# A change to a kernel

A Trainium2 kernel in Tile. Each change is traced through the code before it is run; then its result is given, and at the end why.

## The inputs

From the reference program:

~~~python
D_MODEL = 2048
BATCH = 1
SEQ = 256
DEPTH = 1
HEAD_DIM = 64
N_MIXERS = 4
HEADS_PER_MIXER = 8
GROUP_WIDTH = HEADS_PER_MIXER * HEAD_DIM
MIX_WIDTH = N_MIXERS * GROUP_WIDTH
N_HEADS_TOTAL = N_MIXERS * HEADS_PER_MIXER
SCALE = HEAD_DIM ** -0.5
REL_BUCKETS = 32
REL_MAX_DIST = 2048
DILATED_CONFIGS = ((128, 1), (512, 4), (2048, 16))
SWA_WINDOW = 128
SWA_KV_HEADS = 2
MOBA_BLOCK = 256
MOBA_TOPK = 3
NSA_KV_HEADS = 2
NSA_CMP_BLOCK = 32
NSA_CMP_STRIDE = 16
NSA_CMP_HIDDEN = 128
NSA_SLC_BLOCK = 64
NSA_SLC_TOPN = 16
NSA_WINDOW = 512
BAND_BLOCK = 128
QUERY_CHUNK = 64
N_EXPERTS = 16
N_EXPERT_GROUPS = 4
TOPK_GROUPS = 1
TOPK_EXPERTS = 2
D_EXPERT = 512
NORM_EPS = 1e-6
NEG_INF = -1e30
KV_B = SWA_KV_HEADS * HEAD_DIM
KV_D = NSA_KV_HEADS * HEAD_DIM
IN_COLS = sum(IN_SIZES)
kernel_name = "hybrid_parallel_heads_moe"
_drawn_inputs = setup_inputs
def setup_inputs(seed: int = 0) -> dict:
    key = jax.random.key(seed)
    ks = jax.random.split(key, 24)
    f32 = jnp.float32
    def nrm(k, shape, sc):
        return jax.random.normal(k, shape, f32) * sc
    D, E, F = D_MODEL, N_EXPERTS, D_EXPERT
    cin = NSA_CMP_BLOCK * HEAD_DIM
    return {
        "x": nrm(ks[0], (BATCH, SEQ, D), 1.0),
        "c": nrm(ks[1], (BATCH, D), 1.0),
        "rel_bias": nrm(ks[2], (REL_BUCKETS, N_HEADS_TOTAL), 0.5),
        "router_w": nrm(ks[3], (D, E), D ** -0.5),
        "router_bias": nrm(ks[4], (E,), 0.01),
        "norm1_g": 1.0 + nrm(ks[5], (DEPTH, D), 0.02),
        "norm2_g": 1.0 + nrm(ks[6], (DEPTH, D), 0.02),
        "ada_w": nrm(ks[7], (DEPTH, D, 6 * D), 0.3 * D ** -0.5),
        "ada_b": nrm(ks[8], (DEPTH, 6 * D), 0.02),
        "w_in": nrm(ks[9], (DEPTH, D, IN_COLS), D ** -0.5),
        "nsa_pe_k": nrm(ks[10], (DEPTH, NSA_CMP_BLOCK, HEAD_DIM), 0.5),
        "nsa_pe_v": nrm(ks[11], (DEPTH, NSA_CMP_BLOCK, HEAD_DIM), 0.5),
        "nsa_cmp_w1_k": nrm(ks[12], (DEPTH, cin, NSA_CMP_HIDDEN), cin ** -0.5),
        "nsa_cmp_w2_k": nrm(ks[13], (DEPTH, NSA_CMP_HIDDEN, HEAD_DIM), NSA_CMP_HIDDEN ** -0.5),
        "nsa_cmp_w1_v": nrm(ks[14], (DEPTH, cin, NSA_CMP_HIDDEN), cin ** -0.5),
        "nsa_cmp_w2_v": nrm(ks[15], (DEPTH, NSA_CMP_HIDDEN, HEAD_DIM), NSA_CMP_HIDDEN ** -0.5),
        "sinks": nrm(ks[16], (DEPTH, HEADS_PER_MIXER), 0.5),
        "mix_norm_g": 1.0 + nrm(ks[17], (DEPTH, N_MIXERS, GROUP_WIDTH), 0.02),
        "w_out": nrm(ks[18], (DEPTH, MIX_WIDTH, D), MIX_WIDTH ** -0.5),
        "exp_w_gate": nrm(ks[19], (DEPTH, E, D, F), D ** -0.5),
        "exp_w_up": nrm(ks[20], (DEPTH, E, D, F), D ** -0.5),
        "exp_w_down": nrm(ks[21], (DEPTH, E, F, D), F ** -0.5),
        "final_g": 1.0 + nrm(ks[22], (D,), 0.02),
    }
def setup_inputs(seed=0):
    import zlib
    import numpy as np
    out = dict(_drawn_inputs(seed))
    spreads = {}
    factors = {'norm1_g': 8.0,
     'norm2_g': 5.009,
     'nsa_pe_k': 5.829,
     'nsa_cmp_w2_k': 2.691,
     'sinks': 35.458,
     'mix_norm_g': 8.0,
     'final_g': 8.109}
    for name, (base, spread) in spreads.items():
        noise = np.random.default_rng([zlib.crc32(name.encode()), seed]).standard_normal(out[name].shape)
        drawn = base * np.exp(spread * noise) if base else spread * noise
        out[name] = __import__('jax').numpy.asarray(drawn.astype(out[name].dtype))
    for name, factor in factors.items():
        out[name] = (out[name] * factor).astype(out[name].dtype)
    return out
~~~

## The kernel

This version passes the check below. Parts that the changes do not touch are left out, as marked.

~~~python
import math
from contextlib import ExitStack
import ml_dtypes
import numpy as np
import concourse.bass as bass
import concourse.tile as tile
from concourse import mybir
from concourse._compat import with_exitstack
F32 = mybir.dt.float32
F32R = mybir.dt.float32r
BF = mybir.dt.bfloat16
I32 = mybir.dt.int32
# ... lines 13 to 16 left out
D = 2048
S = 256
KC = D // 128
NE = 16
NP = NE // 2
F = 512
CAP = 64
VEC = {(n, h) for n in ("sc2", "sh2", "g2") for h in range(2)}
TAIL = ("g1",)
# ... lines 26 to 28 left out
MIX = {"A": 0, "B": 1, "C": 2, "D": 3}
UNIT = 1024
TCARGS = {"schedule_with_timeline_sim": True}
NEARLY = 5
SIXTH = 6
ATAG = "ada"
RING = 11
LATE = 3
# ... lines 37 to 45 stand in the diff
HIGH = 0
PACE = {"D": 0, "C": 0.65, "A": 0.5, "B": 0.8}
FRONT = -0.1
AHEAD = 5
W1AT = (1, 3)
COMPAT = (3, 4, 4, 5, 6, 7, 7, 8)
GUORDER = [(c, g) for c in range(6) for g in range(2)] + [(6, 0), (7, 0), (6, 1), (7, 1)]
def shape_constants():
# ... lines 54 to 79 left out
    selm = np.zeros((128, 128), np.float32)
    selm[::32, :] = 1.0
# ... lines 82 to 87 left out
    low = np.broadcast_to(np.tril(np.ones((4, 4), np.float32), -1).reshape(1, 16), (128, 16))
    consts = np.concatenate(
        [ident, upper, selm, sel32, ok.reshape(128, 32), cadd.reshape(128, 32), iota, low], axis=1)
    return {"k_line": line, "k_extra": extra, "k_const": np.ascontiguousarray(consts.astype(np.float32))}
class Stream:
# ... lines 93 to 106 left out
    def pump(self):
        while self.free and self.pos < len(self.units):
            key, load = self.units[self.pos]
            self.pos += 1
            if key is None:
# ... lines 112 to 121 left out
    def done(self, key):
        slot = self.live.pop(key)[1]
        slot[3] -= 1
        if not slot[3] and slot[2]:
            self.free.append(tuple(slot[:3]))
# ... lines 127 to 129 left out
    ctx: ExitStack, tc: tile.TileContext,
    x, ada_w, ada_b, w_in, w1k, w1v, w_out, exp_w_gate, exp_w_up, exp_w_down, final_g,
    pack_rows, pack_rows2, pack_cols, k_line, k_extra, k_const, out,
):
    nc = tc.nc
    V, A, P, G = nc.vector, nc.scalar, nc.tensor, nc.gpsimd
    mm = nc.tensor.matmul
# ... lines 137 to 151 stand in the diff
    gateT = exp_w_gate[0].rearrange("e (c p i) f -> p c e (i f)", p=128, i=2)
    upT = exp_w_up[0].rearrange("e (c p i) f -> p c e (i f)", p=128, i=2)
    downT = exp_w_down[0].rearrange("e (f p) n -> p e f n", p=128)
    def ada_units(col, key, n, kn):
        def mk(u):
            return lambda t: nc.sync.dma_start(
                t.rearrange("p (k n) -> p k n", k=kn), adaT[:, kn * u:kn * u + kn, col:col + n])
# ... lines 159 to 164 left out
    wtiles += [("B", "kb", 0, 2048), ("B", "q", 0, 1536), ("B", "q", 1, 1792)]
# ... lines 166 to 212 left out
    acol = {"sh1": 0, "sc1": 2048, "g1": 4096, "sh2": 6144, "sc2": 8192, "g2": 10240}
# ... lines 214 to 222 left out
    for j in range(8):
# ... lines 224 to 227 left out
        if j % 2:
            units.append(win_units(4)[j // 2])
        elif j:
            units.append(win_units(SIXTH)[j // 2 - 1])
    nw = len(wtiles)
    wkeys = [u[0] for i in range(NEARLY, nw) for u in win_units(i)[3 * (i == SIXTH):]]
    blocks = [k for nm in ("sc2", "g1", "sh2", "g2") if nm not in TAIL for k in ada_blocks(nm)]
# ... lines 235 to 238 left out
    for n, key in enumerate(wkeys):
        order.append(("w",) + key)
# ... lines 241 to 243 left out
        while fi < len(akeys) and fi < (f + FRONT * f * (1 - f)) * len(akeys):
            order.append(("a",) + akeys[fi])
            fi += 1
    order += [("a",) + k for k in akeys[fi:]]
    for it in order:
        if it[0] == "w":
            units.append(win_units(it[1][1])[it[2]])
        elif it[0] == "w1":
            units.append(w1_units(it[1], {"k": w1k, "v": w1v}[it[1]])[it[2]])
        else:
            units.append(ada_block(it[1])[it[2]])
# ... lines 255 to 257 left out
    for i in range(32):
        order2.append(("o",) + opieces[i])
        while fi < len(akeys2) and fi < 1.2 * i + AHEAD:
            order2.append(("a",) + akeys2[fi])
            fi += 1
    order2 += [("a",) + k for k in akeys2[fi:]]
    for it in order2:
        units.append(wout_units(it[1])[it[2]] if it[0] == "o" else ada_block(it[1])[it[2]])
# ... lines 266 to 269 left out
    const = ctx.enter_context(tc.tile_pool(name="const", bufs=1, side="left"))
    psum = ctx.enter_context(tc.tile_pool(name="psum", bufs=1, space=PSUM))
    ring1 = ctx.enter_context(tc.tile_pool(name="ring1", bufs=1, side="left", reuse_waits="tile"))
    tp = ctx.enter_context(tc.tile_pool(name="tp", bufs=1, side="left", reuse_waits="tile"))
    attn_ctx = ctx.enter_context(ExitStack())
    attp = attn_ctx.enter_context(tc.tile_pool(name="attp", bufs=1, side="left", reuse_waits="tile"))
    spl_ctx = ctx.enter_context(ExitStack())
    spl = spl_ctx.enter_context(tc.tile_pool(name="spl", bufs=1, side="right", reuse_waits="tile"))
    h_ctx = ctx.enter_context(ExitStack())
    hp = h_ctx.enter_context(tc.tile_pool(name="hp", bufs=1, side="right", reuse_waits="tile"))
    def ps(tag, shape, name=None, dt=F32):
        return psum.tile(shape, dt, name=name or tag, tag=tag, bufs={"mm": 2, "S": 2, "PT": 2}.get(tag, 1))
# ... lines 282 to 284 left out
    ident = const.tile([128, 128], F32, name="ident")
    nc.sync.dma_start(ident, k_const[:, 0:128])
    kc = const.tile([128, 432], F32, name="kc")
# ... lines 288 to 292 left out
    pkc = const.tile([128, 280], F32, name="pkc")
# ... lines 294 to 300 left out
    upper, selm, sel32 = kc[:, 0:128], kc[:, 128:256], kc[:, 256:288]
# ... lines 302 to 310 left out
    ones = const.tile([128, 128], F32, name="ones")
    V.memset(ones, 1.0)
    def small(shape, name, dt=F32, bufs=2):
        return const.tile(shape, dt, name=name, tag=name, bufs=bufs)
    def rsqrt(dst, v, n, newton=True):
        s = small([128, n], f"rs_s{n}")
# ... lines 317 to 320 left out
        r = small([128, n], f"rs_r{n}")
        V.reciprocal(r, s)
        t = small([128, n], f"rs_t{n}")
# ... lines 324 to 327 left out
    rT = const.tile([128, 128], F32, name="rT")
# ... lines 329 to 331 left out
    cT = const.tile([128, 16], F32, name="cT")
    A.activation(cT, pt[:, 0:16], AF.Silu)
    abT, g1n = rT[:, 16:112], rT[:, 112:128]
    cB = const.tile([128, 16, 32], F32, name="cB")
# ... lines 336 to 338 left out
    gT = const.tile([128, 64], F32, name="gT")
# ... lines 340 to 344 left out
    abP = const.tile([128, 3, 16], F32, name="abP")
# ... lines 346 to 351 left out
    permuted(abP[:, 0, :].unsqueeze(2), abT[:, 48:64].unsqueeze(2), 1, "PT")
    permuted(abP[:, 1, :].unsqueeze(2), abT[:, 64:80].unsqueeze(2), 1, "PT")
    permuted(abP[:, 2, :].unsqueeze(2), g2n.unsqueeze(2), 1, "PT")
    nsink = const.tile([128, 8], F32, name="nsink")
# ... lines 356 to 368 left out
    ssx = const.tile([128, 8], F32, name="ssx")
    vx = const.tile([128, 2], F32, name="vx")
    rx = const.tile([128, 2], F32, name="rx")
    rxb = attp.tile([128, 256], F32, name="rxb", tag="rb", bufs=1)
    xT = attp.tile([128, KC, 256], F32, name="xT", tag="oT")
    def norm1():
# ... lines 375 to 377 left out
                A.activation(junk, x0[t][:, 512 * q:512 * q + 512], AF.Square, accum_out=ssx[:, 4 * t + q:4 * t + q + 1])
        V.tensor_reduce(vx, ssx[:].rearrange("p (t q) -> p t q", t=2), AX.X, OP.add)
        V.tensor_scalar(vx, vx, 1.0 / D, EPS, OP.mult, OP.add)
        rsqrt(rx, vx[:], 2)
        pt = ps("S", [128, 256])
        for t in range(2):
            dg = small([128, 128], "dg", bufs=2)
# ... lines 385 to 390 stand in the diff
        bt = Batch()
        for u in us[::-1]:
            w = stream.get((key, u)).rearrange("p (k n) -> p k n", k=kn)
            for kk in range(kn):
                k = kn * u + kk
                j = k % 4
                bt(mm, acc[32 * j:32 * j + 32, :], cB[:, k, :], w[:, kk, :],
                   start=k < 4, stop=k >= KC - 4, tile_position=(0, 32 * j))
        for u in us:
# ... lines 400 to 406 stand in the diff
        w = stream.get((key, u))
        if acc is None:
            acc = const.tile([128, 1024], F32, name="ada_v", tag="ada_v")
            V.tensor_scalar(acc, w, cT[:, 0:1], None, OP.mult)
        else:
            V.scalar_tensor_tensor(acc, w, cT[:, u:u + 1], acc[:], OP.mult, OP.add)
        stream.done((key, u))
        return acc
    def ada_cols(ev, n, dst, off, gain=None, one=None, tag="PT", bias=None):
        pc = ps(tag, [128, n, 32], name="ada_c")
        if bias is None:
            blocks = ev[:, 0:128 * n].rearrange("p (k j i) -> p j k i", j=4, i=32)
            out_ = lambda j: pc[32 * j:32 * j + 32]
        else:
            blocks = ev[:, 0:128 * n].rearrange("p (c j i two) -> p j c two i", j=4, i=32, two=2)
            out_ = lambda j: pc[32 * j:32 * j + 32].rearrange("p (c two) i -> p c two i", two=2)
        for j in range(4):
            mm(out_(j), selm[:, 0:32] if one is None else one, blocks[:, j],
               start=True, stop=True, tile_position=(0, 32 * j))
        V.transpose(ev[:, 0:32 * n], pc[:].rearrange("p k i -> p (k i)"))
        V.tensor_tensor(dst, ev[:, 0:32 * n].rearrange("p (k i) -> p k i", i=32)[:, :, 0],
                        abT[:, off:off + n] if bias is None else bias, OP.add)
        if gain is not None:
            V.tensor_tensor(dst, dst, gain, OP.mult)
    def spread(cols, dst):
        pr = ps("PT", [128, 4, 128], name="ada_r")
        for i in range(4):
            dg = small([128, 128], "dg", bufs=2)
            V.tensor_scalar(dg, ident, cols[:, i:i + 1], None, OP.mult)
            mm(pr[:, i, :], ones[:], dg[:], start=True, stop=True)
        A.copy(dst, pr[:].rearrange("p i n -> p (i n)"))
    A1 = const.tile([128, KC], F32, name="A1")
    B1 = const.tile([128, KC], F32, name="B1")
    A2 = const.tile([128, KC], F32, name="A2")
    B2 = const.tile([128, KC], F32, name="B2")
    g2c = const.tile([128, KC], F32, name="g2c")
    Hh = hp.tile([128, KC, 256], F32R, name="Hh")
    Hl = hp.tile([128, KC, 256], F32R, name="Hl")
    T = {m: (attp if m == "B" else tp).tile([128, 8, 256], F32, name="T" + m, tag="T" + m) for m in "ABCD"}
    def bias_tiles(i):
        pb = ps("S", [128, 16, 32])
        for u in range(16):
            s0 = 255 - (16 * i + u)
            mm(pb[:, u, :], line[:, s0:s0 + 128], tabs[:], start=True, stop=True)
        for m, n in MIX.items():
            o = T[m][:, :, 16 * i:16 * i + 16].rearrange("p h u -> p u h")
            (A.copy if (i + n) % 2 else V.tensor_copy)(o, pb[:, :, 8 * n:8 * n + 8])
    def three(o, wh, wl, hh, hl, first, last, wstat):
# ... lines 455 to 465 stand in the diff
    def bank(tag):
        b = ps(tag, [128, 2, 256], name="acc")
        mm(b[:].rearrange("p c n -> p (c n)"), zero[:, 0:128], zero[:], start=True, stop=False)
        return b
    def halves(w, tag="whi", tag2="wlo", pool=None):
        bufs = 2 if tag == "v" else SPLITS
        with tc.high_priority(offset=HIGH):
# ... lines 473 to 477 left out
    early = [bank(tag) for tag in ("mm", "mm", "PT", "PT", "S", "pv")]
# ... lines 479 to 511 left out
    for j in range(8):
        ev = None
        for u in range(4):
            ev = ada_acc(("sc1", j), [u], ev, 4, 256)
# ... lines 516 to 521 left out
        ada_cols(ev, 2, A1[:, 2 * j:2 * j + 2], 16 + 2 * j, g1n[:, 2 * j:2 * j + 2], tag=ATAG)
        early_split(2 * j)
        ev = None
        for u in range(4):
            ev = ada_acc(("sh1", j), [u], ev, 4, 256)
        bias_tiles(2 * j + 1)
        ada_cols(ev, 2, B1[:, 2 * j:2 * j + 2], 2 * j, tag=ATAG)
# ... lines 529 to 538 left out
        elif j:
# ... lines 540 to 553 left out
    for i, (m, kind, j, col) in enumerate(wtiles):
        if i < NEARLY:
            continue
        if kind == "g":
            pieces.append((i, 0))
# ... lines 559 to 562 left out
        key = (("w", pieces[n][0]), pieces[n][1])
# ... lines 564 to 567 left out
    evacuated = set()
    def piece_mms(n):
        i, u = pieces[n]
        m, kind, j, col = wtiles[i]
        if kind == "g":
            w = stream.get((("w", i), 0))[:, 0:384].rearrange("p (k n) -> p k n", k=KC)
            o = ps("mm", [128, 256], name="gacc")
# ... lines 575 to 581 left out
            G.memset(gs, 0.0)
            for j in range(4):
                A.copy(gs[32 * j:32 * j + 24], o[32 * j:32 * j + 24, :])
            gp = ps("PT", [128, 2, 24], name="gp")
# ... lines 586 to 593 left out
            acc_banks[i] = ps("mm", [128, 2, 256], name="acc")
        opened = None
        for cc in range(2):
            o = acc_banks[i][:, cc, :]
            for kk in range(4):
                k = 4 * u + kk
                last = k == KC - 1 and cc == 1
                first = k == 0 and cc == 0 and i != SIXTH
                if kind == "v":
                    ts = slice(128 * cc, 128 * cc + 128)
                    ins = three(o, hv[:, kk, :], lv[:, kk, :], Hh[:, k, ts], Hl[:, k, ts], first, last, False)
                else:
                    wh = hv[:, kk, 128 * cc:128 * cc + 128]
                    wl = lv[:, kk, 128 * cc:128 * cc + 128]
                    ins = three(o, wh, wl, Hh[:, k, :], Hl[:, k, :], first, last, True)
                if k == 0:
                    if first:
                        opened = ins
                    elif cc == 1 and opened is not None:
                        behind(ins, opened)
        if u == 3:
            evac(i)
    def transposed_v(vT, dst):
        pv = ps("PT", [128, 2, 128], name="vtr")
        for t in range(2):
            P.transpose(pv[:, t, :], vT[:, 128 * t:128 * t + 128], ident)
        V.tensor_copy(dst, pv[:])
    def evac(i):
        m, kind, j, col = wtiles[i]
        evacuated.add((m, kind, j))
# ... lines 624 to 631 left out
        elif kind == "k":
# ... lines 633 to 636 left out
        elif kind == "v":
# ... lines 638 to 641 left out
        elif kind == "kdc":
            for nm, bb in (("k", b[0]), ("v", b[1])):
                q["c" + nm] = attp.tile([128, 256], F32, name="dc" + nm, tag="dc" + nm)
                (A.copy if nm == "k" else V.tensor_copy)(q["c" + nm], bb)
# ... lines 646 to 658 left out
    def compress():
        q = qkv["D"]
        for nm in "kv":
            blk = attp.tile([128, 16, 2, 16], F32, name="blk", tag="blk", bufs=1)
            G.memset(blk, 0.0)
            z = ps("pv", [128, 2, 128], name="z")
# ... lines 665 to 674 left out
            yield
            part = ps("pv", [128, 128], name="part")
# ... lines 677 to 685 left out
            yield
            hid = ps("pv", [128, 2, 16], name="hid")
# ... lines 688 to 690 left out
            yield
            if nm == "k":
                kp = ps("pv", [128, 2, 15], name="kcp")
# ... lines 694 to 696 left out
                G.memset(q["kc"], 0.0)
                for o in range(2):
                    V.tensor_copy(q["kc"][64 * o:64 * o + 64, :, o, :], kp[64 * o:64 * o + 64])
            else:
                vp = ps("pv", [128, 2, 64], name="vcp")
# ... lines 702 to 706 left out
                G.memset(vc, 0.0)
# ... lines 708 to 710 left out
            yield
    def cmp_probs():
# ... lines 713 to 718 left out
        yield
        pc = attp.tile([128, 2, 8, 32], F32, name="pc", tag="blk", bufs=1)
        G.memset(pc, 0.0)
        pv = pc[:, :, :, 0:15]
        bc = lambda ap: ap[:, :, 0:15].unsqueeze(2).broadcast_to([128, 2, 8, 15])
        for t in range(2):
            for v in range(2):
                V.scalar_tensor_tensor(pv[:, t].rearrange("p (m v) n -> p v m n", v=2)[:, v],
# ... lines 727 to 729 left out
        V.tensor_reduce(st, pv, AX.X, OP.max)
        for t in range(2):
            V.tensor_tensor(pv[:, t], pv[:, t], st[:, t].unsqueeze(2).broadcast_to([128, 8, 15]), OP.subtract)
        yield
        for t in range(2):
            A.activation(pv[:, t], pv[:, t], AF.Exp)
            V.tensor_tensor(pv[:, t], pv[:, t], cok[:, t:t + 1, 0:15].broadcast_to([128, 8, 15]), OP.mult)
        V.tensor_reduce(st, pv, AX.X, OP.add)
# ... lines 738 to 740 left out
        for t in range(2):
            V.tensor_tensor(pv[:, t], pv[:, t], st[:, t].unsqueeze(2).broadcast_to([128, 8, 15]), OP.mult)
        yield
        pcT = attp.tile([128, 2, 256], F32, name="pcT")
        pp = ps("pv", [128, 2, 256], name="pcTp")
# ... lines 746 to 751 left out
        yield
    def attention(m):
# ... lines 754 to 756 left out
        if m == "D":
            yield from comp
            yield from cmp_probs()
# ... lines 760 to 773 left out
        def scores(n, bt):
            t, var = items[n]
            sps = [ps("S", [128, 384], name="sp") for _ in range(2)]
            qh = [q["q"][64 * v:64 * v + 64, t, :] for v in range(2)]
            kh = [ktile(t, var, v) for v in range(2)]
            for v in (1, 0):
                bt(mm, sps[v][:, 0:128], qh[v][:, 0:128], kh[v][:, 0:128], start=True, stop=True)
            for v in (1, 0):
                bt(mm, sps[v][:, 128:384], qh[v][:, 128:256], kh[v], start=True, stop=True)
            den2 = small([128, 2, 2], "den", bufs=4)
            es2 = small([128, 2, 2], "es", bufs=4) if m == "B" else None
            probs[n] = (den2, es2)
            for v in range(2):
                sp, h = sps[v], head(t, v)
                Th = T[m][:, h, :]
                pr = attp.tile([128, 384], F32, name="prob", tag="prob", bufs=4)
                mx = small([128, 2], "mx", bufs=4)
                V.tensor_tensor_reduce(out=pr[:, 0:128], in0=sp[:, 0:128], in1=Th[:, 128:256], scale=1.0, scalar=3e38,
                                       op0=OP.add, op1=OP.min, accum_out=mx[:, 0:1])
                V.tensor_tensor_reduce(out=pr[:, 128:384], in0=sp[:, 128:384], in1=Th, scale=1.0, scalar=3e38,
                                       op0=OP.add, op1=OP.min, accum_out=mx[:, 1:2])
                if m == "B":
                    V.tensor_scalar(mx, mx, nsink[:, h:h + 1], None, OP.min)
                den = den2[:, v]
                A.activation(pr[:, 0:128], pr[:, 0:128], AF.Exp, bias=mx[:, 0:1], scale=-1.0, accum_out=den[:, 0:1])
                A.activation(pr[:, 128:384], pr[:, 128:384], AF.Exp, bias=mx[:, 1:2], scale=-1.0, accum_out=den[:, 1:2])
                if m == "B":
                    A.activation(es2[:, v], mx, AF.Exp, bias=sink[:, h:h + 1])
                probs[n, v] = pr
        def normalise(n):
            t, var = items[n]
            den, es = probs.pop(n)
            if es is not None:
                V.tensor_tensor(den, den[:], es[:], OP.add)
            V.reciprocal(den, den[:])
            if m == "D":
                gate = q["g"][:, :, 2 * t:2 * t + 2, var].rearrange("p t v -> p v t")
                V.tensor_tensor(den, den[:], gate, OP.mult)
            for v in range(2):
                pr = probs[n, v]
                A.mul(pr[:, 0:128], pr[:, 0:128], den[:, v, 0:1])
                A.mul(pr[:, 128:384], pr[:, 128:384], den[:, v, 1:2])
        def transp(n, bt):
            for v in range(2):
                pr = probs.pop((n, v))
                pp = ps("PT", [128, 384])
                for b in range(3):
                    bt(P.transpose, pp[:, 128 * b:128 * b + 128], pr[:, 128 * b:128 * b + 128], ident)
                sb = attp.tile([128, 384], F32, name="probT", tag="probT", bufs=4)
                A.copy(sb, pp[:])
                PTs[n, v] = sb
        def values(n, bt):
            t, var = items[n]
            first = var in (0, 1)
            last = var in (0, 2)
            if first:
                opv[t] = ps("pv", [128, 256], name="opv")
            o = opv[t]
            oh = [o[64 * v:64 * v + 64, :] for v in range(2)]
            pT = [PTs.pop((n, v)) for v in range(2)]
            for v in range(2):
                if m == "D" and first:
                    h = head(t, v)
                    bt(mm, oh[v], q["vc"][:, h // 4, h % 4, :], q["pcT"][:, h // 4, :], start=True, stop=False)
            for v in (1, 0):
                bt(mm, oh[v], vtile(t, var, v, 0), pT[v][:, 0:256], start=first and m != "D", stop=False)
            for v in (1, 0):
                bt(mm, oh[v][:, 128:256], vtile(t, var, v, 1), pT[v][:, 256:384], start=False, stop=last)
            if last:
                o = opv.pop(t)
                s = attp.tile([128, 256], F32, name="sq", tag="sq", bufs=2)
                A.activation(s, o[:], AF.Square)
                A.copy(oT[:, 4 * mi + t, :], o[:])
                sq[t] = s
        ssum = attp.tile([128, 256], F32, name="ssum", tag="dck", bufs=1)
        def sums(t):
            if t == 1:
                V.tensor_tensor(ssum, sq[0][:], sq[1][:], OP.add)
# ... lines 852 to 858 stand in the diff
            bt = Batch()
            if n >= 2:
                values(n - 2, bt)
                if items[n - 2][1] in (0, 2):
# ... lines 863 to 869 stand in the diff
                normalise(n)
            yield
        pb = ps("pv", [128, 2], name="ssqp")
        for t in range(2):
            mm(pb[:, t:t + 1], ssum[:, 128 * t:128 * t + 128], ones[:, 0:1], start=True, stop=True)
# ... lines 875 to 880 stand in the diff
            V.tensor_scalar(dg, ident, rb[:, t:t + 1], None, OP.mult)
            mm(rr[:, 128 * t:128 * t + 128], ones[:], dg[:], start=True, stop=True)
        for t in range(4):
            ci = 4 * mi + t
            V.scalar_tensor_tensor(oT[:, ci, :], oT[:, ci, :], gmix[:, ci:ci + 1], rr[:], OP.mult, OP.mult)
        yield
    def run(gen):
        for _ in gen:
            pass
    side = []
    credit = [0.0]
    def step(r):
        credit[0] += r
        while credit[0] >= 1:
            credit[0] -= 1
            while side:
                got = next(side[0], "end")
                if got == "wait":
                    credit[0] = 0
                    return
                if got != "end":
                    break
                side.pop(0)
    acc_of = {}
    def ada_finish(key, ev):
        nm, b, width = key
        n = width // 128
# ... lines 908 to 914 stand in the diff
        one = ones[:, 0:32] if width == 1024 else None
        if nm == "g2":
            ada_cols(ev, n, g2c[:, d], 80 + 4 * b, one=one)
        else:
            dst, bias = (A2, abP[:, 1, d]) if nm == "sc2" else (B2, abP[:, 0, d])
            ada_cols(ev, n, dst[:, d], 0, abP[:, 2, d] if nm == "sc2" else None, one=one, bias=bias)
    late_cols = []
    def ada_item(key, u):
        if key[2] == 1024:
            r = ada_acc_v(key, u, acc_of.get(key))
        elif u % 2 == 0:
# ... lines 926 to 929 left out
        if u == KC * key[2] // UNIT - 1:
            ev = acc_of.pop(key)
            late_cols.append([0, lambda: ada_finish(key, ev)])
    def finish_cols(age):
        for c in late_cols:
            c[0] += 1
        while late_cols and late_cols[0][0] > age:
            late_cols.pop(0)[1]()
# ... lines 938 to 941 left out
    for it in order:
        if it[0] == "w":
# ... lines 944 to 948 left out
            finish_cols(DELAY)
            piece_mms(pn)
            pn += 1
            for _ in range(COMPAT.count(pn)):
                next(comp, None)
            step(PACE[m])
            if u == 3 and wtiles[i][1:3] == ("q", 0) or pn == 1:
                side.append(attention(m))
        elif it[0] == "a":
            ada_item(it[1], it[2])
    finish_cols(0)
    h_ctx.close()
    op_ctx = ctx.enter_context(ExitStack())
    ohl = op_ctx.enter_context(tc.tile_pool(name="ohl", bufs=1, side="right", reuse_waits="tile"))
# ... lines 963 to 969 left out
    while len(side) > 1:
        step(1)
    osp = {}
    def wsplit(ii):
        key = (("o", opieces[ii][0]), opieces[ii][1])
# ... lines 975 to 981 left out
    ss1 = const.tile([128, 2, 5], F32, name="ss1")
    late = wrA = bsb = rt = xt = g1b = fa8 = selb = None
    def attention_done():
        nonlocal late, wrA, bsb, rt, xt, g1b, fa8, selb
        while side:
            step(1)
        osplit("B")
        attn_ctx.close()
        late = ctx.enter_context(tc.tile_pool(name="late", bufs=1, side="left", reuse_waits="tile"))
        xt = late.tile([128, 2, D], F32, name="xt")
        g1b = late.tile([128, 2, 512], F32, name="g1b", tag="y1")
        stream.add_slots(late, [f"s{i}" for i in range(LATE)])
        fa8 = late.tile([8, 512], F32, name="fa8")
        G.dma_start(fa8[0:4], final_g.rearrange("(q n) -> q n", q=4))
        G.dma_start(fa8[4:8], pack_rows[48:64, :].rearrange("(q r) n -> q (r n)", q=4))
        wrA = late.tile([128, KC, 32], F32, name="wrA", tag="sg")
        G.memset(wrA, 0.0)
        wrP = late.tile([128, KC, NE], F32, name="wrP", tag="he")
        permuted(wrP[:], wr, NE, "pv")
        V.tensor_tensor(wrA[:, :, 0:16], wrP[:], A2[:].unsqueeze(2).broadcast_to([128, KC, 16]), OP.mult)
        wb = late.tile([128, KC, 16], F32, name="wb", tag="y2")
# ... lines 1003 to 1019 stand in the diff
        for t in range(2):
            xs = xt[:, t, c0:c0 + w]
            V.tensor_tensor(tms[:, t, 0:w], banks[n, h.start][t], g1b[:, n % 2, h], OP.mult)
            V.tensor_tensor(xs, xs, tms[:, t, 0:w], OP.add)
        for t in range(2):
            i = n + h.start // 256
            A.activation(tms[:, t, 0:w], xt[:, t, c0:c0 + w], AF.Square, accum_out=ss1[:, t, i:i + 1])
    def router_part(n):
        x1T = late.tile([128, 4, 256], F32, name="x1T", tag="y2")
        for kk in range(0, 4, 2):
            px = ps("PT", [128, 2, 256])
            for i in range(2):
                k = 4 * n + kk + i
                for t in range(2):
                    P.transpose(px[:, i, 128 * t:128 * t + 128],
                                xt[:, t, 256 * (k // 2) + i:256 * (k // 2) + 256:2], ident)
# ... lines 1036 to 1041 left out
    def logits(c):
        if c == 6:
            rts = late.tile([128, 256], F32, name="rts", tag="heT")
            A.copy(rts, rt[:])
            for t in range(2):
                ins = mm(lg[:, t, :], rts[:, 128 * t:128 * t + 128], sel32[:, 0:16], start=t == 0, stop=False).ins
                if t == 0:
                    opened = ins
                else:
                    behind(ins, opened)
        x1T = late.tile([128, 4, 256], F32, name="x1T", tag="y2")
        px = ps("PT", [128, 2, 256])
        for t in range(2):
            for i in range(2):
                P.transpose(px[:, i, 128 * t:128 * t + 128], xt[:, t, 256 * c + i:256 * c + 256:2], ident)
        for i in range(2):
            (A.copy if i else V.tensor_copy)(x1T[:, i, :], px[:, i, :])
        for i in range(2):
            for t in range(2):
# ... lines 1061 to 1066 stand in the diff
            ada_item(it[1], it[2])
            continue
# ... lines 1069 to 1075 stand in the diff
            xload(XLOAD.index(i))
        if stream.pos >= nbefore and not once:
            once.append(1)
            stream.add_slots(late, ONCE, 0)
        for ii in range(i, min(i + SPLITS, len(opieces))):
            wsplit(ii)
        hi, lo = osp.pop(i)
        if n < 3:
# ... lines 1084 to 1092 left out
        else:
            h, q = divmod(u, 4)
            if q == 0:
                banks[n, 256 * h] = [ps("mm" if h else "S", [128, 512], name="oacc")[:, 0:256] for _ in range(2)]
            hi, lo = [a.rearrange("p (k n) -> p k n", k=4) for a in (hi, lo)]
            for t in range(2):
                ts = slice(128 * t, 128 * t + 128)
                for kk in range(4):
# ... lines 1101 to 1107 stand in the diff
            router_part(RPART.index((n, u)))
        if n == 3 and u % 4 == 3:
            add_part(3, slice(256 * (u // 4), 256 * (u // 4) + 256))
# ... lines 1111 to 1116 stand in the diff
    stream.add_slots(late, ["y0", "y1", "y2"])
    v1 = const.tile([128, 2], F32, name="v1")
    V.tensor_reduce(v1, ss1[:], AX.X, OP.add)
    V.tensor_scalar(v1, v1, 1.0 / D, EPS, OP.mult, OP.add)
    rs1 = const.tile([128, 2], F32, name="rs1")
    root = rsqrt(rs1, v1[:], 2)
    A.activation(small([128, 1], "warm"), root[:, 0:1], AF.Sigmoid)
    z3 = [128, 2, 16]
    def rt_(name, shape=z3):
        return late.tile(shape, F32, name=name)
    logit = rt_("logit")
    for t in range(2):
        V.scalar_tensor_tensor(logit[:, t], lg[:, t], rs1[:, t:t + 1], bsb[:], OP.mult, OP.add)
    aff = rt_("aff")
    known = A.activation(aff, logit, AF.Sigmoid).ins
# ... lines 1132 to 1143 left out
    ahead = late.tile([128, 10, 4, 8], F32, name="ahead", tag="heT")
# ... lines 1145 to 1151 left out
    sel = late.tile(z3, BF, name="sel")
# ... lines 1153 to 1159 left out
    comb2 = const.tile([128, 2, 16], F32, name="comb2")
# ... lines 1161 to 1165 left out
    posm = const.tile([128, 2, 16], F32, name="posm")
    V.scalar_tensor_tensor(posm, rk[:, 0:2], 1.0, sel[:], OP.add, OP.mult)
    def y(t, cs):
        return xt[:, t, cs]
# ... lines 1170 to 1173 left out
    def xview(t, c):
        return xt[:, t, 256 * c:256 * c + 256].rearrange("p (m i) -> p i m", i=2)
# ... lines 1176 to 1186 left out
    def slots(q):
        oh4[q] = late.tile([128, 2, 4, CAP], F32R, name="oh4", tag="oh4", bufs=2)
        for t in range(2):
            ins = V.tensor_tensor(oh4[q][:, t], iota.unsqueeze(1).broadcast_to([128, 4, CAP]),
                            posm[:, t, 4 * q:4 * q + 4].unsqueeze(2).broadcast_to([128, 4, CAP]), OP.is_equal)
        return ins.ins
    def weights(p):
# ... lines 1194 to 1197 left out
        M = late.tile([128, 256], F32R, name="M", tag="M", bufs=2)
# ... lines 1199 to 1202 left out
        wsl = late.tile([128, 1], F32, name="wsl", tag="wsl", bufs=2)
# ... lines 1204 to 1207 left out
    def gather(q):
        xg = xgs[q] = ep.tile([128, KC, 4 * CAP], F32, name="xg", tag="xg", bufs=1)
        for c in range(KC // 2):
            if q == 0 and 2 <= c + 1 < KC // 2:
                xsplit(c + 1, ins)
            pg = ps("pv" if c % 2 else "ada", [128, 2, 4 * CAP], name="pg")
# ... lines 1214 to 1217 left out
            for i in range(2):
# ... lines 1219 to 1221 left out
                else:
                    ins = V.tensor_scalar(xg[:, k, :], pg[:, i, :], A2[:, k:k + 1], B2[:, k:k + 1], OP.mult, OP.add).ins
            yield
# ... lines 1225 to 1227 left out
    first = gather(0)
    next(first)
    ssy = const.tile([128, 2, 7], F32, name="ssy")
    fgr, g2r = [], []
    for p in range(NP):
        xg = xgs[p // 2]
        gp = ps("mm", [128, 512], name="gatep")
        up = ps("mm", [128, 512], name="upp")
        for n, (c, g) in enumerate(GUORDER):
            if p == 0 and c < 6 and g == 0 or p == 0 and c == 6:
                next(first, None)
            if (c, g) == (6, 0):
                weights(p)
            if p == 0 and n in (6, 8, 10, 12):
                b = n // 2 - 3
                if b % 2 == 0:
                    g2r.append(late.tile([128, 1024], F32, name="g2r", tag=ONCE[3 + b // 2]))
# ... lines 1245 to 1247 left out
            bt = Batch()
            for i in range(2):
                k = 2 * c + i
                if not p:
                    bt = Batch()
                for e in (1, 0):
                    w = stream.get(keys[e])[:, 512 * i:512 * i + 512]
                    s0 = 2 * CAP * (p % 2) + CAP * e
                    bt(mm, o[64 * e:64 * e + 64, :], xg[:, k, s0:s0 + CAP], w, start=k == 0, stop=k == KC - 1)
            for key in keys:
                stream.done(key)
        run(first)
        if p == 0:
            yo2 = late.tile([128, 2, 512], F32, name="yo", tag="yo")
        sg = late.tile([128, F], F32, name="sg", tag="sg", bufs=1)
        A.activation(sg, gp[:], AF.Silu)
        he = late.tile([128, F], F32, name="he", tag="he", bufs=1)
# ... lines 1265 to 1270 left out
        if p == NP - 1:
            for h in range(2):
                fgr.append(stream.spare(f"fgr{h}"))
                for b in range(2):
                    pf = ps("pv", [128, 512], name="pf")
# ... lines 1276 to 1279 left out
        heT = late.tile([128, 4, 128], F32, name="heT", tag="heT", bufs=1)
# ... lines 1281 to 1284 left out
        def scatter(i, cs, yh, yl):
            w = cs.stop - cs.start
            for t in range(2):
                o = ps("PT" if w == 512 else "S", [128, 512], name="sco")[:, 0:w]
                ts = slice(128 * t, 128 * t + 128)
                M = st[p]["M"][:, ts]
                if yl is None:
# ... lines 1292 to 1296 left out
                if p == NP - 1:
                    on_v = w < 512 and t
                    jk = late.tile([128, 512], F32, name="jk2", tag="he" if on_v else "sg", bufs=1)
# ... lines 1300 to 1304 left out
                    if i + t == 0:
                        A.activation(small([128, 1], "warm"), ssy[:, 0, 0:1], AF.Sqrt)
        last = p == NP - 1
        downs = [(slice(512 * n, 512 * n + 512), n) for n in range(4 - last)]
        if last:
            downs += [(slice(1536 + 128 * c, 1664 + 128 * c), 3) for c in range(4)]
        pend = None
        for i, (cs, n) in enumerate(downs):
            w = cs.stop - cs.start
            dn = ps("S" if w == 512 else "mm", [128, 512], name="dn")[:, 0:w]
            for f in range(4):
                if not last or n < 2:
# ... lines 1317 to 1319 left out
                elif n == 2:
# ... lines 1321 to 1327 left out
                bt = Batch()
                for e in (1, 0):
                    bt(mm, dn[64 * e:64 * e + 64, :], heT[:, f, 64 * e:64 * e + 64], ws[e], start=f == 0, stop=f == 3)
# ... lines 1331 to 1339 left out
            else:
                yhl = late.tile([128, 2, 512], F32R, name="yhl", tag="yhl", bufs=2)
# ... lines 1342 to 1347 left out
    def final_norm(parts):
        vy = small([128, 2], "vy")
        V.tensor_reduce(vy, ssy[:, :, 0:parts], AX.X, OP.add)
        V.tensor_scalar(vy, vy, 1.0 / D, EPS, OP.mult, OP.add)
        ry = small([128, 2], "ry")
# ... lines 1353 to 1363 left out
    most = const.tile([128, 1], F32, name="most")
    V.tensor_reduce(most, tot[:], AX.X, OP.max)
    full = const.tile([128, 1], I32, name="full")
# ... lines 1367 to 1374 left out
    with tc.If(some > 0):
        rinv = late.tile([128, 2], F32, name="rinv", tag="wsl", bufs=2)
        V.reciprocal(rinv, rs1[:])
        for t in range(2):
            for n in range(4):
                for c in (2 * n, 2 * n + 1):
                    V.tensor_tensor(xview(t, c), xpart(xh, t, c).bitcast(F32), xpart(xl, t, c).bitcast(F32), OP.add)
                V.tensor_scalar(xt[:, t, 512 * n:512 * n + 512], xt[:, t, 512 * n:512 * n + 512], rinv[:, t:t + 1],
                                None, OP.mult)
        with tc.For_i(0, NE, 1) as e:
            one = bass.ds(e, 1)
            for t in range(2):
                col = small([128, 1], "wcol")
                V.tensor_copy(col, comb2[:, t, one])
                hT = ep.tile([128, KC, 128], F32, name="hTo", tag="xg", bufs=1)
                for k0 in range(0, KC, 4):
                    pg = ps("pv", [128, 4, 128], name="pgo")
                    for i in range(4):
                        for x_ in (xh, xl):
                            mm(pg[:, i, :], x_[:, t, i % 2, 64 * (k0 + i - i % 2):64 * (k0 + i - i % 2) + 128].bitcast(F32), ident,
                               start=x_ is xh, stop=x_ is xl)
# ... lines 1396 to 1398 left out
                acc = [ps("mm", [128, 512], name="acco") for _ in range(2)]
                for k in range(KC):
                    for w_, o in ((exp_w_gate, acc[0]), (exp_w_up, acc[1])):
                        rows_ = w_[0, one, 256 * (k // 2):256 * (k // 2) + 256, :].rearrange("e (p i) f -> e p i f", i=2)
                        w = wo(o is acc[1], rows_[:, :, k % 2])
                        mm(o[:], hT[:, k, :], w, start=k == 0, stop=k == KC - 1)
                sg = late.tile([128, F], F32, name="sgo", tag="sg", bufs=1)
                A.activation(sg, acc[0][:], AF.Silu)
                he = late.tile([128, F], F32, name="heo", tag="he", bufs=1)
# ... lines 1408 to 1411 left out
                heT = late.tile([128, 4, 128], F32, name="heTo", tag="heT", bufs=1)
# ... lines 1413 to 1429 left out
def arrays_of(inputs):
# ... lines 1431 to 1437 left out
    got["pack_cols"] = np.ascontiguousarray(np.concatenate(
        [np.asarray(inputs["nsa_cmp_w2_k"])[0], np.asarray(inputs["nsa_cmp_w2_v"])[0], tab3,
         np.broadcast_to(np.asarray(inputs["sinks"])[0], (128, 8)),
         np.broadcast_to(np.asarray(inputs["router_bias"]), (128, NE)), wr], axis=1))
    got.update(shape_constants())
    return got
def kernel(**inputs):
# ... lines 1445 to 1448 left out
    for name, a in arrays_of(inputs).items():
        arrays[f"in_{name}_dram"] = a
        args.append(nc.dram_tensor(f"in_{name}_dram", a.shape, mybir.dt.from_np(a.dtype), kind="ExternalInput").ap())
    args.append(nc.dram_tensor("out_0_dram", (1, S, D), F32, kind="ExternalOutput").ap())
# ... lines 1453 to 1456 left out
~~~

## The check

Each version is built for the chip and then run in the instruction-level simulator with its race detector on. The run must end, and the outputs must be finite and agree with the reference within bounds. A version can fail by a data race, a semaphore race, a deadlock, NaN or inf, wrong values, a read of memory that it has not written, or a refusal by the build. The simulator fills memory that was never written with NaN and refuses most reads of bytes that still belong to an earlier tile. Tile gives a tile its slot at its first write; tiles of one tag take their slots in the order in which the code first writes them, while other ready work may be reordered; a deadlock over slots is found when the kernel is built.

## Change 1, to the kernel above

~~~diff
--- before.py
+++ after.py
@@ -37,9 +37,9 @@
 EXTRA = 0
 WORDER = ((0, range(6)), (1, range(6)), (0, (6, 7)), (1, (6, 7)), (2, range(8)), (3, range(8)))
 RPART = ((1, 7), (2, 1), (3, 1))
-ADONE = 4
-BSTEP = 3
-XLOAD = (6, 8, 15, 22)
+ADONE = 12
+BIAS = 18
+XLOAD = (12, 13, 15, 22)
 ONCE = ("yhl", "yhl", "yo", "ga", "gb")
 DELAY = 1
 SPLITS = 2
@@ -137,15 +137,23 @@
     def behind(ins, other):
         tc.add_manual_dep(ins, other.name, mybir.DependencyInfo(
             mybir.DependencyClass.NoSync, mybir.DependencyReason.DATA), reason="order")
+    chain = [None, False]
+    def chained(ins, first=False):
+        if chain[1]:
+            if first and chain[0] is not None:
+                behind(ins, chain[0])
+            chain[0] = ins
     class Batch:
         prev = None
         def __call__(self, op, *args, **kw):
             if self.prev is None:
                 ins = op(*args, **kw).ins
+                chained(ins, True)
             else:
                 with tc.high_priority():
                     ins = op(*args, **kw).ins
                 behind(ins, self.prev)
+                chained(ins)
             self.prev = ins
     adaT = ada_w[0].rearrange("(k p) n -> p k n", p=128)
     winT = w_in[0].rearrange("(k p) n -> p k n", p=128)
@@ -385,6 +393,7 @@
             V.tensor_scalar(dg, ident, rx[:, t:t + 1], None, OP.mult)
             mm(pt[:, 128 * t:128 * t + 128], ones[:], dg[:], start=True, stop=True)
         V.tensor_copy(rxb, pt)
+    g1ev = []
     def ada_acc(key, us, acc, kn, width):
         if acc is None:
             acc = ps("ada", [128, width])
@@ -400,7 +409,12 @@
             stream.done((key, u))
         if kn * (us[-1] + 1) < KC:
             return acc
-        ev = small([128, 512], "ada_ev", bufs=1)
+        if key[0] == "g1":
+            if not g1ev:
+                g1ev.append(const.tile([128, 1024], F32, name="g1ev", tag="ada_v"))
+            ev = g1ev[0][:, 512 * (key[1] % 2):512 * (key[1] % 2) + 512]
+        else:
+            ev = small([128, 512], "ada_ev", bufs=1)
         A.copy(ev[:, 0:width], acc)
         return ev
     def ada_acc_v(key, u, acc):
@@ -455,11 +469,13 @@
         if wstat:
             ins = mm(o, wl, hh, start=first, stop=False)
             mm(o, wh, hl, start=False, stop=False)
-            mm(o, wh, hh, start=False, stop=last)
+            end = mm(o, wh, hh, start=False, stop=last)
         else:
             ins = mm(o, hh, wl, start=first, stop=False)
             mm(o, hl, wh, start=False, stop=False)
-            mm(o, hh, wh, start=False, stop=last)
+            end = mm(o, hh, wh, start=False, stop=last)
+        chained(ins.ins, True)
+        chained(end.ins)
         return ins.ins
     zero = attp.tile([128, 512], BF, name="zero")
     G.memset(zero, 0.0)
@@ -852,7 +868,22 @@
             elif t > 1:
                 V.tensor_tensor(ssum, ssum[:], sq[t][:], OP.add)
         N = len(items)
-        for n in range(N + 2):
+        if m == "B":
+            while (m, "q", 1) not in evacuated:
+                yield "wait"
+            for b in range(2 * N + 2):
+                bt = Batch()
+                if b % 2 == 0:
+                    if b:
+                        transp(b // 2 - 1, bt)
+                    if b < 2 * N:
+                        scores(b // 2, bt)
+                        normalise(b // 2)
+                elif b > 1:
+                    values(b // 2 - 1, bt)
+                    sums(b // 2 - 1)
+                yield
+        for n in range(0 if m == "B" else N + 2):
             if n < N:
                 while (m, "q", items[n][0] // 2) not in evacuated:
                     yield "wait"
@@ -863,7 +894,7 @@
                     sums(items[n - 2][0])
             if 1 <= n <= N:
                 transp(n - 1, bt)
-                if n == N and m != "B":
+                if n == N:
                     stream.add_slots(tp, ["T" + m], 2)
             if n < N:
                 scores(n, bt)
@@ -875,6 +906,8 @@
         rb = small([128, 2], "rb")
         V.tensor_scalar(rb, pb[:], 1.0 / 512, EPS, OP.mult, OP.add)
         rsqrt(rb, rb[:], 2, newton=False)
+        if m == "B":
+            yield
         rr = ps("pv", [128, 256], name="rr")
         for t in range(2):
             dg = small([128, 128], "dg", bufs=2)
@@ -908,7 +941,7 @@
         d = slice(4 * b, 4 * b + n)
         if nm == "g1":
             pr = ps("PT", [128, 512], name="g1p")
-            mm(pr[:], selm, ev[:], start=True, stop=False)
+            mm(pr[:], selm, ev, start=True, stop=False)
             mm(pr[:], ident[0:8, 4 + b:5 + b].broadcast_to([8, 128]), fa8[:], start=False, stop=True)
             A.copy(g1b[:, b % 2], pr[:])
             return
@@ -1003,17 +1036,20 @@
         V.tensor_tensor(wb, wrP[:], B2[:].unsqueeze(2).broadcast_to([128, KC, 16]), OP.mult)
         wbs = late.tile([128, 16], F32, name="wbs")
         V.tensor_reduce(wbs, wb[:].rearrange("p k e -> p e k"), AX.X, OP.add)
-        bb = ps("pv", [128, 16], name="bb")
-        mm(bb[:], ones[:], wbs[:], start=True, stop=True)
-        bsb = late.tile([128, 16], F32, name="bsb")
-        V.tensor_copy(bsb, bb[:])
         selb = late.tile([128, 2, 128], BF, name="selb")
         V.tensor_copy(selb[:, 0], upper)
         V.tensor_copy(selb[:, 1], ones[:])
         rt = ps("pv", [128, 256], name="rt")
+        return wbs
+    def router_bias(wbs):
+        bb = ps("PT", [128, 16], name="bb")
+        mm(bb[:], ones[:], wbs[:], start=True, stop=True)
+        b = late.tile([128, 16], F32, name="bsb")
+        V.tensor_copy(b, bb[:])
+        return b
     def xload(n):
         for t in range(2):
-            nc.sync.dma_start(xt[:, t, 512 * n:512 * n + 512], x[0, 128 * t:128 * t + 128, 512 * n:512 * n + 512])
+            (G if n < 2 else nc.sync).dma_start(xt[:, t, 512 * n:512 * n + 512], x[0, 128 * t:128 * t + 128, 512 * n:512 * n + 512])
     def add_part(n, h):
         tms = late.tile([128, 2, 512], F32, name="tm", tag="y0")
         c0, w = 512 * n + h.start, h.stop - h.start
@@ -1061,6 +1097,8 @@
                 mm(lg[:, t, :], x1T[:, i, 128 * t:128 * t + 128], wrA[:, 2 * c + i, 0:16], start=False,
                    stop=c == 7 and i == 1 and t == 1)
     banks, once, lg = {}, [], None
+    chain[1] = True
+    next(side[0], None)
     i = -1
     for it in order2:
         if it[0] == "a":
@@ -1069,7 +1107,10 @@
         i += 1
         n, u = it[1:]
         if i == ADONE:
-            attention_done()
+            wbs = attention_done()
+            finish_cols(0)
+        if i == BIAS:
+            bsb = router_bias(wbs)
         if i > ADONE:
             finish_cols(DELAY)
         if i in XLOAD:
@@ -1101,7 +1142,8 @@
                     ci = 4 * MIX["DCAB"[q]] + kk
                     three(banks[n, 256 * h][t], hi[:, kk, :], lo[:, kk, :], Oh[:, ci, ts], Ol[:, ci, ts],
                           q == 0 and kk == 0, q == 3 and kk == 3, False)
-        step(BSTEP)
+        if i < ADONE:
+            next(side[0], None)
         if n < 3 and u == 7:
             add_part(n, slice(0, 512))
         if (n, u) in RPART:
@@ -1111,6 +1153,7 @@
             if u == 3:
                 lg = ps("S", [128, 2, 16], name="lg")
             logits(6 + u // 4)
+    chain[1] = False
     op_ctx.close()
     spl_ctx.close()
     ep = ctx.enter_context(tc.tile_pool(name="ep", bufs=1, side="right", reuse_waits="tile"))
~~~

### Trace

1. The hunks in order.
 - Constants: `ADONE` 4→12, `BSTEP` dropped, `BIAS = 18` added, `XLOAD` now (12, 13, 15, 22).
 - `chain`/`chained`: NoSync edges between PE groups, hooked into `Batch` and `three`.
 - `ada_acc`: g1 evacuates into `g1ev`, [128,1024] F32, const tag "ada_v", two halves.
 - `three`: captures the third matmul as `end`.
 - `attention`: mixer B gets its own loop of `2 * N + 2` trips, its `add_slots` condition is simplified, and one yield is added before `rr`.
 - `ada_finish`: the operand is `ev` instead of `ev[:]`.
 - `attention_done`: returns `wbs`; `router_bias` puts `bb` in PSUM tag "PT" instead of "pv".
 - `xload`: n < 2 moves to the GpSimd queue.
 - Main loop: one `next(side[0], None)` before it and one per trip while `i < ADONE`; `finish_cols(0)` at 12; chain on, then off.

2. When is mixer B's output first needed? `WORDER` gives i=0..5 as n=0, u=0..5; i=6..11 as n=1, u=0..5; i=12,13 as n=0, u=6,7; i=14,15 as n=1, u=6,7. With the mixer order "DCAB", B is the last quarter, u=6 and 7, so its first use is i=12. `attention_done()` runs at the head of trip 12 and calls `osplit("B")` there, before the products of that trip. The order is sufficient.

3. B's loop by hand. `sums(b // 2 - 1)` takes the item index as t, which fits N=4 with items (t, 0); the lines that fill `items` are left out.
 - b=0: scores 0, normalise 0. b=1: nothing.
 - b=2: transp 0, scores 1. b=3: values 0, sums 0.
 - b=6: transp 2, scores 3. b=8: transp 3 only. b=9: values 3, sums 3.
 Each `prob` is normalised one even trip before its transposition. Tags "prob" and "probT" have four slots and at most two items are live. "sq" has two slots: `sq[0]` is read at sums(1), before the third square is written. The dictionaries `probs` and `PTs` are popped once each.

4. Can the generator stall or `side[0]` be absent? B waits for `("B","q",1)`, the last listed tile; once `order` is done it is in `evacuated`. `while len(side) > 1: step(1)` stops with one generator left: when A ends, the inner loop advances B once and breaks. After that there are at most 12 yields (10 trips, one before `rr`, one final) against 1 + 12 calls. An exhausted generator returns None without being popped, and `attention_done` meets "end" and pops it. That closes.

5. PSUM. Does the longer life of B's attention collide with the output accumulators? In the slowest case the initial call runs b=0 and trip i runs b=i+1, so the last scores (b=6) fall at i=5. The n=1 accumulators open at i=6. The lines choosing banks for n < 3 are left out, but if n=0 holds "mm" and n=1 holds "S", the last "S" tiles of B precede n=1's. "PT" and "pv" are used by B within single steps; pb and rr follow in code order. With `permuted(..., "pv")` and `rt` coming after B has ended at i=12, "pv" has one live tile at a time.

6. g1 bookkeeping. Items are emitted while `fi < 1.2 * i + AHEAD`. Before trip 12, fi < 1.2*11+5 = 18.2, giving 19 items. A g1 block has 2048*512/(128*1024), that is 16*512/1024 = 8 units, so blocks 0 and 1 are finished and waiting in `late_cols`; block 2 is not. Could the second evacuation overwrite a pending first? Block 0 uses columns 0:512 and block 1 uses 512:1024, so both survive. `finish_cols(0)` at 12 raises both ages to at least 1 and emits both, after `fa8` and `g1b` exist.

7. Later reuse: block 2's 24th item comes after i=16 (1.2*16+5 = 24.2) and refills half 0, whose reader was emitted at 12. Its finish is at 18 with `DELAY` 1, into `g1b[:, 0]`, read by add_part(0) at i=13 and needed by add_part(2) at i=23. Block 3 completes after i=22 and finishes at 24; add_part(1) read `g1b[:, 1]` at 15. Every pair is in the right order, and Tile tracks the overwrites.

8. The "ada_v" tag is shared with `ada_acc_v`. Those accumulators belong to sc2, sh2 and g2, whose finishes are all emitted by the time `finish_cols(0)` after `order` has run. `g1ev` is first written in `order2`, g1 being the `TAIL`. One slot, equal size, no space growth.

9. `xt` is created at i=12; xload(0) follows in that same trip, xload(1) at 13, xload(2) at 15, xload(3) at 22. The adds come at 13, 15, 23 and later. router_part(0) at (1,7) follows add_part. The GpSimd queue may carry a plain F32 load into SBUF; the Trainium skill's DMA page allows plain direct DMAs from GpSimd, with software descriptors. Tile supplies the semaphores.

10. `wbs` has its own tag and lives until i=18; `wb` in "y2" is freed by its reduction. `bsb` is assigned in the outer function, and its reader `logit` comes after the loop. `bb` is a plain "PT" tile: PE writes it, VectorE copies it out. Legal.

11. Can the chain make a cycle? Every edge points from a newer PE instruction to an older one in code order: `three` links its first matmul back and records the third, and `Batch` links its first back and records each. Slot waits also point to older tiles' readers, and steps 5–8 show code order needs no slot held by a later reader. Within `three` the middle matmuls may move, but accumulation into one bank keeps its tracked order; the skill's TensorE page states that MATMULs start and complete in program order.

12. Would `stream.add_slots(late, ONCE, 0)` meet `late` still None before trip 12? It needs `stream.pos >= nbefore`, whose definition is left out. If it marks the end of `order2`, 64 units past its start, then about 31 consumed plus 11 ring and 6 T slots gives 48 at i=12. The stream consumes units nearly in order, so fewer slots before 12 cause delay, not a stall.

13. Weighing: no certain fault appears. The riskiest new access is the pair of pending g1 rows, closed by `512 * (key[1] % 2)` together with `finish_cols(0)` at trip 12; the next is the "S" banks at i=6, closed by the step count. Residual doubt rests on the unseen bank choice and `nbefore`. The forecast is a pass.

Verdict before the run: it passes the check (chance of passing: 82 in 100).

### Result

The version passed the check. It also gave the right result on a Trainium2 chip.

## Why change 1 passed

A near version read memory that it had not written, or went out of bounds:

~~~text
RuntimeError: Attempt to read data for sbuf tensor g1b_5579 (id: 763) accessed memory that's potentially conflicting with
  - sq_5378 (line 854, id: 729)
  - sq_5444 (line 854, id: 739)
~~~

From that version to this one:

~~~diff
--- before.py
+++ after.py
@@ -394,4 +394,5 @@
             mm(pt[:, 128 * t:128 * t + 128], ones[:], dg[:], start=True, stop=True)
         V.tensor_copy(rxb, pt)
+    g1ev = []
     def ada_acc(key, us, acc, kn, width):
         if acc is None:
@@ -409,5 +410,10 @@
         if kn * (us[-1] + 1) < KC:
             return acc
-        ev = small([128, 512], "ada_ev", bufs=1)
+        if key[0] == "g1":
+            if not g1ev:
+                g1ev.append(const.tile([128, 1024], F32, name="g1ev", tag="ada_v"))
+            ev = g1ev[0][:, 512 * (key[1] % 2):512 * (key[1] % 2) + 512]
+        else:
+            ev = small([128, 512], "ada_ev", bufs=1)
         A.copy(ev[:, 0:width], acc)
         return ev
@@ -936,5 +942,5 @@
         if nm == "g1":
             pr = ps("PT", [128, 512], name="g1p")
-            mm(pr[:], selm, ev[:], start=True, stop=False)
+            mm(pr[:], selm, ev, start=True, stop=False)
             mm(pr[:], ident[0:8, 4 + b:5 + b].broadcast_to([8, 128]), fa8[:], start=False, stop=True)
             A.copy(g1b[:, b % 2], pr[:])
@@ -1103,4 +1109,5 @@
         if i == ADONE:
             wbs = attention_done()
+            finish_cols(0)
         if i == BIAS:
             bsb = router_bias(wbs)
~~~

The place most easily broken is the read of `g1b[:, 0]` by `add_part(0)` at i=13. `g1b` takes its memory from `late`, opened at i=12 after `attn_ctx.close()` frees the pool that held `sq`. Its only writer is `A.copy(g1b[:, b % 2], pr[:])` in a deferred `ada_finish`.

In the `order2` loop `finish_cols` otherwise runs only for `i > ADONE`. Block 0 is already waiting by i=12. In the near version the call at 13 would raise its age to 1, and `late_cols[0][0] > age` with `DELAY = 1` needs 2, so the write would be traced at 14, after the read. The message says just that: a read of `g1b` met bytes of two `sq` tiles. It names the tiles but not the reading instruction; `add_part(0)` is likely.

The added `finish_cols(0)` at `ADONE` pops every entry of age 1 or more, so the write is traced first. It flushes two blocks: `g1ev` gives them separate halves, where `ada_ev` had one slot. Keeping `ada_ev` with the early flush is not run.

The deciding rule, that a tile's bytes must be written under its own name before most reads, comes from the check and the message.

The trace in hindsight. Steps 6 and 7 decided it: 19 items by i=12, so blocks 0 and 1 (8 units each) are pending; `finish_cols(0)` emits both at 12, before the read at 13. Recounts agree: block 2 completes after i=16 and finishes at 18, block 3 after 22 and at 24; mixer B has 12 yields against 13 calls. Step 6 asked about overwriting and did not spell out that, without the flush, the write falls at 14. Steps 2 and 5 rested on left-out lines for `n < 3`, step 3 on those filling `items`. Step 12 guessed `nbefore` and the slot counts. The pass settles the doubts over `nbefore` and the banks in the simulator, and the chip run gave the right result.

To carry over. When a deferred finish writes a tile in a newly opened pool, count the trip at which the delay really emits that write against the first reader's trip, and check that results still waiting in one tile have separate parts of it.
